# A change to a kernel

A Trainium2 kernel in raw Bass. Each change is traced through the code before it is run; then its result is given, and at the end why.

## The inputs

From the reference program:

~~~python
D_MODEL = 2048
BATCH = 1
SEQ = 256
DEPTH = 1
N_BRANCHES = 3
POOL_WINDOWS = (2, 4, 8, 16)
N_POOL_GROUPS = 4
POOL_DIM = D_MODEL // 2
POOL_GROUP_DIM = POOL_DIM // N_POOL_GROUPS
CONV_DIM = D_MODEL // 2
CONV_WIDTH = 3
N_HEADS = 8
HEAD_DIM = 128
N_KV_HEADS = 2
GROUP = N_HEADS // N_KV_HEADS
ATTN_DIM = N_HEADS * HEAD_DIM
IDX_HEADS = 16
IDX_DIM = 64
TOPK_MAX = 256
Q_BLOCK = 128
NUM_BUCKETS = 32
MAX_EXACT = NUM_BUCKETS // 2
MAX_DISTANCE = 128
BRANCH_DIM = D_MODEL // 2
MLP_HIDDEN = 4 * D_MODEL
NORM_EPS = 1e-6
IN_SPLITS = (POOL_DIM, CONV_DIM, CONV_DIM, CONV_DIM, ATTN_DIM, N_KV_HEADS * HEAD_DIM,
             N_KV_HEADS * HEAD_DIM, IDX_HEADS * IDX_DIM, IDX_DIM, IDX_HEADS)
IN_WIDTH = sum(IN_SPLITS)
CTX_LEN = 256
GRID_W = 64
ATT_W = (3 * D_MODEL) // 4
N_Q_HEADS = ATT_W // HEAD_DIM
N_KV_HEADS_2 = 4
Q_PER_KV = N_Q_HEADS // N_KV_HEADS_2
KV_W = N_KV_HEADS_2 * HEAD_DIM
FNET_W = D_MODEL // 4
N_FNET_GROUPS = 4
FNET_GROUP = FNET_W // N_FNET_GROUPS
def setup_inputs(seed=0):
    out = dict(first_inputs(seed))
    for name, value in second_inputs(seed + 1).items():
        if name != "x":
            out[name + "_2"] = value
    return out
def setup_inputs(seed=0):
    import zlib
    import numpy as np
    out = dict(_drawn_inputs(seed))
    spreads = {}
    factors = {'ctx_2': 5.758,
     'b_ada_2': 8.0,
     'norm_g_2': 8.0,
     'q_norm_g_2': 8.0,
     'k_norm_g_2': 8.0,
     'final_g_2': 5.563}
    for name, (base, spread) in spreads.items():
        noise = np.random.default_rng([zlib.crc32(name.encode()), seed]).standard_normal(out[name].shape)
        drawn = base * np.exp(spread * noise) if base else spread * noise
        out[name] = __import__('jax').numpy.asarray(drawn.astype(out[name].dtype))
    for name, factor in factors.items():
        out[name] = (out[name] * factor).astype(out[name].dtype)
    return out
~~~

## The kernel

This version passes the check below. Parts that the changes do not touch are left out, as marked.

~~~python
import math
from collections import defaultdict
from contextlib import ExitStack
import numpy as np
import concourse.bass as bass
from concourse import mybir
from concourse.alu_op_type import AluOpType as ALU
ACT = mybir.ActivationFunctionType
AX = mybir.AxisListType.X
F32 = mybir.dt.float32
F32R = mybir.dt.float32r
D = 2048
EPS = 1e-6
KC = 2
NRAW = 5
# ... lines 16 to 20 left out
def constants():
# ... lines 22 to 34 left out
    rs = np.tile(np.stack([-si, si], 2).reshape(256, 128), (1, 4))
    rc = rc.reshape(2, 128, 512).transpose(1, 0, 2).reshape(128, 1024)
    rs = rs.reshape(2, 128, 512).transpose(1, 0, 2).reshape(128, 1024)
# ... lines 38 to 41 left out
    cd = np.concatenate([np.cos(b), -np.sin(b)], 1) / math.sqrt(256 * 128)
    f = {"k_ident": np.eye(128), "k_recip": np.tile(1.0 / np.arange(1, 17), (128, 1)), "k_onehot": onehot, "k_cm": cm, "k_rc": rc, "k_rs": rs,
# ... lines 44 to 50 stand in the diff
        self.nkt, self.kt0, self.fresh = nkt, kt0, fresh
        self.w = w.rearrange("(k p) n -> p k n", p=128)[:, wk0:wk0 + nkt, :]
        self.n = sum(c[1] for c in cols)
class Steps:
    def __init__(self, sem):
        self.sem, self.n = sem, 0
    def up(self):
        self.n += 1
        return 1
def job_list(a):
    w_in, w_in2 = a["w_in"][0], a["w_in_2"][0]
# ... lines 62 to 69 stand in the diff
            Job("pool1", "W", "x0", w_in, blk(512), "pool", 1)]
    for b in range(2):
        jobs += [Job(f"cu{b}", "W", "x0", w_in, blk(1024 + 512 * b), "cu", b),
                 Job(f"cc{b}", "W", "x0", w_in, blk(2048 + 512 * b), "cc", b),
                 Job(f"cb{b}", "W", "x0", w_in, blk(3072 + 512 * b), "cb", b)]
    jobs += [Job("q0", "W", "x0", w_in, blk(4096), "copy"), Job("q1", "W", "x0", w_in, blk(4608), "copy")]
# ... lines 76 to 99 left out
    def pa(c):
# ... lines 101 to 104 left out
def program(nc, a, out, scratch_e, scratch_x):
    ctx = ExitStack()
    with ctx:
        ctx.enter_context(nc.allow_low_precision("float32 values are kept in two exact float32r parts"))
        jobs = job_list(a)
        chunks, of, given = [], {}, [0, 0]
        for i, j in enumerate(jobs):
            of[j.name] = j
            j.pair, j.first = i % 2, len(chunks)
            chunks += [(j, k) for k in range(0, j.nkt, KC)]
            j.end = len(chunks)
            j.before = given[j.pair]
            given[j.pair] += RELEASES[j.ep]
            j.after = given[j.pair]
        NQ = len(chunks)
# ... lines 120 to 126 stand in the diff
            ada_after[q].append(n)
            n += 1
        loads = []
        ada_at = {}
        for q in range(NQ):
# ... lines 132 to 135 left out
        pe_at, act_at, dve_at = defaultdict(list), defaultdict(list), defaultdict(list)
        def side(table, q, part, *arg):
            table[q].append((part, arg))
        side(pe_at, 5, "vectors_b")
        side(dve_at, 6, "vectors_b", 0)
        side(act_at, 6, "vectors_b")
        side(dve_at, 7, "vectors_b", 1)
        for u in range(2, 8):
            side(pe_at, u - 1, "turn_x", u)
# ... lines 145 to 150 stand in the diff
        for u in range(12):
            q = of["vw"].end + 1 + 4 * (u // 2)
            if u % 2 == 0:
                side(pe_at, q, "index_dots", u)
            side(act_at, q + 1, "index_relu", u)
            side(dve_at, q + 1 + 2 * (u % 2), "index_sum", u)
        for tt in range(2):
# ... lines 158 to 186 left out
        for tt in range(2):
            side(dve_at, of["wo3"].end + tt, "x1_add", tt)
        for tt in range(2):
# ... lines 190 to 203 left out
        for s, q0, n in ((1, of["wo0"].first + 9, 1), (2, of["kc"].first + 6, 2), (3, of["vc"].first + 7, 2)):
# ... lines 205 to 251 left out
        raw = [sb(f"raw{i}", [128, KC, 512]) for i in range(NRAW)]
# ... lines 253 to 263 left out
        whi, wlo = split_buffers("whi", 64), split_buffers("wlo", 192)
        op0_at = line(64)
        op0h, op0l = sb("op0h", [128, 16, 256], F32R), sb("op0l", [128, 16, 256], F32R)
        op1_at = line(64)
        op1h, op1l = sb("op1h", [128, 16, 256], F32R), sb("op1l", [128, 16, 256], F32R)
        tmp = [sb(f"tmp{i}", [128, 512]) for i in range(6)]
        ident = sb("ident", [128, 128])
        vat = sb("vat", [128, 112])
        vbt = sb("vbt", [128, 114])
        csil = sb("csil", [128, 32])
        abt = sb("abt", [128, 32, 2])
# ... lines 275 to 280 stand in the diff
        stat = sb("stat", [128, 420])
# ... lines 282 to 284 left out
        def bg(name, shape, kb, dt=F32):
            return at(name, shape, big + int(kb * 1024), dt)
        qb = bg("qb", [128, 8, 256], 0)
# ... lines 288 to 296 left out
        mk = bg("mk", [128, 2, 256], 26)
        mx = bg("mx", [128, 16, 256], 28)
        cu = bg("cu", [128, 4, 256], 32)
        pw = bg("pw", [128, 4, 2, 256], 36)
        junk0 = bg("junk0", [128, 2048], 36)
        cz = bg("cz", [128, 4, 258], 44)
        gt = [bg(f"gt{i}", [128, 4, 256], 44 + 4 * i) for i in range(2)]
        x0 = bg("x0", [128, 2, 2048], 52)
        yah, yal = bg("yah", [128, 8, 256], 52, F32R), bg("yal", [128, 8, 256], 60, F32R)
        cm = bg("cm", [128, 2, 256], 68)
        oneh = bg("oneh", [128, 384], 70)
        vst = bg("vst", [128, 128], 71.5)
# ... lines 309 to 344 left out
        def col(name, n=2):
            if name not in columns:
                columns[name] = used[0]
                used[0] += n
                assert used[0] <= 420
            return stat[:, columns[name]:columns[name] + n]
        bank = [ctx.enter_context(nc.psum_tensor(f"ps{i}", [128, 512], F32)) for i in range(8)]
        def pair_of(job):
            return bank[2 * job.pair], bank[2 * job.pair + 1]
        def half(ps):
            return ps[:, :].rearrange("p (k t) -> p k t", k=2)
        def sem(name):
            return ctx.enter_context(nc.semaphore("s_" + name))
        s_raw = [sem(f"raw{i}") for i in range(NRAW)]
        s_hi, s_lo, s_pe = sem("chunk_high"), sem("chunk_low"), sem("chunk_done")
        s_pair = [sem("pair0_read"), sem("pair1_read")]
        s_ada, s_adam, s_adav, s_a5 = sem("ada_block"), [sem("gate_summed0"), sem("gate_summed1")], sem("gate_added"), sem("gate_bias")
        s_adaq, s_adaf = sem("ada_quarters"), sem("ada_folded")
# ... lines 363 to 374 stand in the diff
        s_idx, s_idxr, s_idxs, s_mk = sem("index_dots"), sem("index_relu"), sem("index_sum"), sem("mask")
        s_v1 = sem("v1")
        s_winr, s_pwm, s_psc, s_phi, s_plo = sem("pool_window"), sem("pool_weight"), sem("pool_scaled"), sem("pool_high"), sem("pool_operand")
        s_cy, s_chi, s_clo = sem("conv_taps"), sem("conv_high"), sem("conv_operand")
# ... lines 379 to 404 left out
        norm_no = {v: i + 1 for i, v in enumerate(norms)}
        QK = ("kc", "k", "qq0", "qq1", "qq2")
        SILU = ("za0", "za1", "zb", "za2")
        ROWS = ("x0", "ctx", "x1", "x2")
        def norm_col(name, tt):
            w = 4 if name in QK else 1
            c = col(f"n_{name}{tt}", 2 * w)
            return c[:, 0:w], c[:, w:2 * w]
# ... lines 413 to 427 stand in the diff
                                         ("c_2", 16, "l (r c) -> (l r) c"), ("c_ctx_2", 16, "(r c) -> r c")):
                        sp.dma_start(vsu[r0:r0 + n, :], a[name] if pat is None else a[name].rearrange(pat, c=128)).then_inc(s_vb, 16)
                        r0 += n
                    sp.dma_start(vsu[82:114, :], a["b_ada_2"][:, 0:4096].rearrange("l (r c) -> (l r) c", c=128)).then_inc(s_vb, 16)
                if i >= NRAW:
                    was, mm = loads[i - NRAW]
                    if was == "w":
                        sp.wait_ge(s_lo, mm + 1)
                    else:
                        sp.wait_ge(s_ada, mm + 1)
# ... lines 438 to 461 left out
        def _(pool):
            def rstd(name, tt):
                r = norm_no[name, tt]
                dst = norm_col(name, tt)[1]
                pool.wait_ge(s_var, r)
                pool.tensor_tensor(dst, dst, mhalf[:, 0:dst.shape[-1]], ALU.pow).then_inc(s_rstd, 1)
            def ada_sum(j):
                g = gbc[:, 512 * (j - 8):512 * (j - 7)]
                pool.wait_ge(s_ada, 8 * j + 8)
                pool.partition_all_reduce(tmp[4 + j % 2][:, :], tmp[4 + j % 2][:, :], 128, bass.bass_isa.ReduceOp.add).then_inc(s_adam[j % 2], 1)
                pool.wait_ge(s_a5, 32)
                pool.wait_ge(s_adam[j % 2], 1 + (j - 8) // 2)
# ... lines 474 to 481 stand in the diff
            pool.dma_start(gqk[:, 0, :], a["q_norm_g_2"].partition_broadcast(128).rearrange("p a n -> p (a n)")).then_inc(s_gqk, 16)
            pool.dma_start(gqk[:, 1, :], a["k_norm_g_2"].partition_broadcast(128).rearrange("p a n -> p (a n)")).then_inc(s_gqk, 16)
# ... lines 484 to 491 stand in the diff
                           bass.AP(scratch_e.tensor, 8 * SKEW, [[384, 8], [0, 128], [1, 384]])).then_inc(s_skew, 16)
# ... lines 493 to 496 left out
            pool.dma_start(g1b[:, :], a["norm_gains"][0, 1:2, :].partition_broadcast(128).rearrange("p a n -> p (a n)")).then_inc(s_g1b, 16)
            for i in range(4):
                t, c = i // 2, 1024 * (i % 2)
                pool.wait_ge(s_pe, of["g20"].first + 8 + 6 * i)
                pool.dma_start(X[:, t, c:c + 1024], a["x"][0, 128 * t:128 * t + 128, c:c + 1024]).then_inc(s_xr, 16)
            for i in range(4):
                t, c = i // 2, 1024 * (i % 2)
                pool.wait_ge(s_pe, of["g23"].end + 2 * i)
# ... lines 505 to 544 left out
            for i in range(4):
                t, c = i // 2, 1024 * (i % 2)
                pool.wait_ge(s_pe, of["pa0"].first + 4 * i)
# ... lines 548 to 550 left out
            pool.wait_ge(s_pe, of["pa3"].end)
            pool.dma_start(fgb[:, :], a["final_g_2"].partition_broadcast(128)).then_inc(s_fgb, 16)
            ada_sum(11)
            rstd("x3", 0)
            rstd("x3", 1)
# ... lines 556 to 567 stand in the diff
                    for tt in range(2):
                        mm = pe.transpose(bank[4 + kt % 4][:, 128 * tt:128 * tt + 128], x0[:, tt, 128 * kt:128 * kt + 128], ident[:, :])
                    mm.then_inc(s_turn0, 1)
            def turn_x(u):
                s, kp = u // 8, u % 8
                if s == 0:
                    turn_x0(u)
                    return
                src = (None, ctxs, macc, macc)[s]
                ps = bank[4 + u % 4]
                if kp == 0:
                    pe.wait_ge(s_rows, 2 * s)
                if kp >= 4:
                    pe.wait_ge(s_turned, u - 11)
                elif kp == 0 and s == 1:
                    pe.wait_ge(s_ya, 8)
                    pe.wait_ge(s_acol, 1)
                elif s == 2:
                    pe.wait_ge(s_turned, u - 11)
                elif kp == 0 and s == 3:
                    pe.wait_ge(s_qkr, 2)
                for i in range(4):
# ... lines 590 to 595 stand in the diff
            def bias_row():
                pe.wait_ge(s_oneh, 16)
                pe.wait_ge(s_relb, 16)
                pe.wait_ge(s_oper, 8)
                pe.matmul(bank[4][0:8, 0:384], a5[0:32, 0:8], oneh[0:32, :], start=True, stop=True).then_inc(s_erow, 1)
            def ada_fold():
                pe.wait_ge(s_adaq, 16)
                pe.matmul(bank[6][:, 0:256], foldm[:, :], quart[:, :, :, :], start=True, stop=True).then_inc(s_adaf, 1)
            def index_dots(u):
                tt, _, i = units[u]
                nh, nk = (2, 256) if tt else (4, 128)
                if u == 0:
                    pe.wait_ge(s_pair[of["qi0"].pair], of["qi0"].after)
                    pe.wait_ge(s_pair[of["qi1"].pair], of["qi1"].after)
# ... lines 610 to 620 left out
            def pool_weight(g):
# ... lines 622 to 723 left out
            def fourier_d(g):
                pe.wait_ge(s_ftr, g + 1)
                if g:
                    pe.wait_ge(s_fv, g)
                for i in range(2):
# ... lines 729 to 735 stand in the diff
                if job.x in ("x0", "ctx", "x1", "x2"):
                    pe.wait_ge(s_oper, 8 * ("x0", "ctx", "x1", "x2").index(job.x) + k // 2 + 1)
                elif job.x == "pool":
                    pe.wait_ge(s_plo, k // 2 + 1)
                elif job.x == "conv":
                    pe.wait_ge(s_clo, k // 2 + 1)
                elif job.x == "ya":
# ... lines 743 to 753 left out
            def chunk(q, tts=(0, 1), half=None):
                job, k = chunks[q]
                banks = pair_of(job)
                xh, xl = hi_of[job.x], lo_of[job.x]
                h, l = whi[job.mode][q % NSPL], wlo[job.mode][q % NSPL]
                if k == 0 and job.before:
                    pe.wait_ge(s_pair[job.pair], job.before)
                elif job.name == "qi1" and k == 0:
# ... lines 762 to 767 stand in the diff
                    if q == 0:
                        pe.wait_ge((s_lo0, s_lo)[kk], 1)
                        pe.wait_ge((s_oper0, s_oper)[kk], 1)
                    ka, first, last = job.kt0 + k + kk, k + kk == 0, k + kk == job.nkt - 1
# ... lines 772 to 789 left out
                if half == 0:
                    if q == NQ - 1:
                        mm.then_inc(s_o2half, 1)
                elif 1 in tts:
                    mm.then_inc(s_pe, 1)
                elif q == NQ - 1:
                    mm.then_inc(s_o2first, 1)
            def warm(n):
# ... lines 798 to 812 stand in the diff
                    parts[name](*arg)
                chunk(q)
            for q in range(NQ - NSPL, NQ):
                chunk(q, (0,))
            for half in range(2):
                for q in range(NQ - NSPL, NQ):
# ... lines 819 to 824 stand in the diff
                act.wait_ge(s_raw[i], v)
                if q >= NSPL:
                    act.wait_ge(s_pe, q - NSPL + 1)
                act.activation(whi[job.mode][q % NSPL][:, :, 0:job.n], raw[i][:, :, 0:job.n], ACT.Copy).then_inc(s_hi, 1)
            def square(src, junk, name, tt):
                act.activation(junk, src[:, tt, :], ACT.Square, accum_out=norm_col(name, tt)[0]).then_inc(s_sumsq, 1)
            def ctx_square(tt):
                act.wait_ge(s_ctxin[tt], 32)
                if tt:
                    act.wait_ge(s_sumsq, 3)
                square(ctxs, ctxj[:, :], "ctx", tt)
            def x1_square(tt):
                act.wait_ge(s_x1, tt + 1)
                square(X, macc[:, tt, :], "x1", tt)
# ... lines 839 to 848 stand in the diff
                    turn_x0(u)
                    return
                ps, tm = bank[4 + u % 4], tmp[2 + u % 2]
                act.wait_ge(s_turn, u - 7)
                if kp >= 2:
                    act.wait_ge(s_oper, u - 1)
                if u == 8:
                    act.wait_ge(s_acol, 1)
                elif u == 24:
                    act.wait_ge(s_dnsq, 8)
                for j in range(2):
                    kt = 2 * kp + j
                    scale = (None, acol[:, kt, 1:2], vat[:, 32 + kt:33 + kt], acol[:, kt, 0:1])[s]
                    bias = (0.0, abt[:, kt, 1:2], 0.0, abt[:, kt, 0:1])[s]
                    i = act.activation(tm[:, 256 * j:256 * j + 256], ps[:, 256 * j:256 * j + 256], ACT.Identity, bias=bias, scale=scale)
                i.then_inc(s_turned, 1)
            def vectors_b():
                act.wait_ge(s_vbt, 1)
                act.activation(csil[:, :], vbt[:, 50:82], ACT.Sigmoid).then_inc(s_csig, 1)
            def index_relu(u):
# ... lines 869 to 872 left out
            def pool_scale(g):
# ... lines 874 to 876 left out
                for dt in range(2):
                    c = 2 * g + dt
                    act.activation(tmp[5][:, 256 * dt:256 * dt + 256], bank[7][:, 256 * dt:256 * dt + 256], ACT.Copy,
                                   scale=vbt[:, c:c + 1]).then_inc(s_psc, 1)
# ... lines 881 to 894 left out
            def scale_qk(s, tt):
                job, rs = of[QK[s]], norm_col(QK[s], tt)[1]
# ... lines 897 to 912 left out
            def softmax2_exp(h):
                e = h % 2
                for tt in range(2):
# ... lines 916 to 919 left out
                    act.activation(tmp[2 * e + tt][:, :], bank[4 + 2 * e + tt][:, :], ACT.Exp, bias=st[:, 1:2], scale=ATT_SCALE,
                                   accum_out=st[:, 2:3]).then_inc(s_exp2, 1)
            def turn2(h):
                e = h % 2
                for tt in range(2):
                    act.wait_ge(s_tr2, 2 * h + tt + 1)
                    act.activation(tmp[2 * e + tt][:, :], bank[4 + 2 * e + tt][:, :], ACT.Copy).then_inc(s_trr2, 1)
            def values2(h):
                act.wait_ge(s_atv, h + 1)
                act.activation(op1h[:, h, :], tmp[4 + h % 2][:, 0:256], ACT.Copy).then_inc(s_ahi, 1)
            def fourier_t(g):
# ... lines 931 to 935 left out
                act.activation(tmp[4][:, :], bank[6][:, :], ACT.Copy).then_inc(s_ftr, 1)
# ... lines 937 to 948 stand in the diff
            def ep_kk(job, b0, b1):
                act.activation(kt1[:, :, :], half(b0), ACT.Copy).then_inc(s_pair[job.pair], 1)
                act.activation(kid[:, :], b1[:, 0:256], ACT.Copy).then_inc(s_pair[job.pair], 1)
            def ep_vw(job, b0, b1):
                for tt, b in ((0, b0), (1, b1)):
                    act.activation(v1[:, tt, :], b[:, 0:256], ACT.Copy).then_inc(s_v1, 1)
            def ep_pool(job, b0, b1):
                for i, b in ((0, b0), (1, b1)):
                    act.activation(pu[job.arg][:, 2 * i:2 * i + 2, 8:264], half(b), ACT.Copy).then_inc(s_pair[job.pair], 1)
            def ep_cu(job, b0, b1):
                if job.arg:
                    act.wait_ge(s_pair[of["cb0"].pair], of["cb0"].after)
                for i, b in ((0, b0), (1, b1)):
                    act.activation(cu[:, 2 * i:2 * i + 2, :], half(b), ACT.Copy).then_inc(s_pair[job.pair], 1)
# ... lines 963 to 1031 left out
            def ep_qk(job, b0, b1):
                s = QK.index(job.name)
                t1 = (tmp[4], tmp[5]) if s == 0 else (rot[0], rot[1])
                for tt, b in ((0, b0), (1, b1)):
                    ss = norm_col(job.name, tt)[0]
# ... lines 1037 to 1074 left out
            def ep_o2(job, b0, b1):
                c = job.arg
                for tt in range(2):
                    if c == 3 and tt == 1:
                        for i in range(2):
                            act.wait_ge(s_o2v, 8 + i)
                            act.activation(tmp[3][:, 256 * i:256 * i + 256], X2[:, 1, 1536 + 256 * i:1792 + 256 * i], ACT.Square,
                                           accum_out=col("x3_halves")[:, i:i + 1]).then_inc(s_o2sq, 1)
                        break
                    act.wait_ge(s_o2v, 2 * c + tt + 1)
                    act.activation(tmp[2 * (c % 2) + tt][:, :], X2[:, tt, 512 * c:512 * c + 512], ACT.Square,
                                   accum_out=ss_all[:, 2, tt, c:c + 1]).then_inc(s_o2sq, 1)
                if c == 3:
                    act.wait_ge(s_rstd, norm_no["x3", 1])
                    act.wait_ge(s_o2g, 6)
                    x = X2[:, 1, 0:768]
# ... lines 1091 to 1110 stand in the diff
                if q + AHEAD < NQ:
                    high(q + AHEAD)
                if q in ends and ends[q].ep in eps:
                    if q < NQ - 1:
                        act.wait_ge(s_pe, q + 1)
                    eps[ends[q].ep](ends[q], *pair_of(ends[q]))
        @block.vector
# ... lines 1118 to 1124 stand in the diff
                x, h = raw[landed["w", q][0]][:, :, 0:job.n], whi[job.mode][q % NSPL][:, :, 0:job.n]
                v.wait_ge(s_hi, q + 1)
                v.tensor_tensor(wlo[job.mode][q % NSPL][:, :, 0:job.n], x, h.bitcast(F32), ALU.subtract).then_inc(s_lo, 1)
# ... lines 1128 to 1157 left out
            def variance(name, tt, n):
                ss, rs = norm_col(name, tt)
# ... lines 1160 to 1167 left out
            def low_x0(u, j):
                k = 2 * u + j
                v.wait_ge(s_x0hi, k + 1)
                i = v.scalar_tensor_tensor(op0l[:, k, :], bank[4 + k % 4][:, 0:256], vat[:, k:k + 1], op0h[:, k, :].bitcast(F32), ALU.mult, ALU.subtract)
                if j:
                    i.then_inc(s_oper, 1)
                elif u == 0:
                    i.then_inc(s_oper0, 1)
            def turn_x(u):
                if u < 8:
                    low_x0(u, 0)
                    low_x0(u, 1)
                    return
                s, k = u // 8, 2 * (u % 8)
                h, l, x = (op0h, hch)[s == 1][:, k:k + 2, :], (op0l, hcl)[s == 1][:, k:k + 2, :], half(tmp[2 + u % 2])
                if u == 8:
                    v.wait_ge(s_pe, of["b23"].end)
                v.wait_ge(s_turned, u - 7)
# ... lines 1186 to 1191 stand in the diff
                    v.tensor_copy(vbt[:, :], bank[3][:, 128:242]).then_inc(s_vbt, 1)
                else:
# ... lines 1194 to 1196 left out
            def bias_row():
                v.wait_ge(s_erow, 1)
                v.tensor_copy(erow[0:8, :], bank[4][0:8, 0:384]).then_inc(s_erow_v, 1)
            def index_sum(u):
                tt, par, i = units[u]
                nh, nk = (2, 256) if tt else (4, 128)
                s, first = sc[:, tt, 0:nk], u in (0, 8)
# ... lines 1204 to 1222 left out
            def top_rounds(tt, r):
# ... lines 1224 to 1241 left out
            def pool_window(g):
# ... lines 1243 to 1263 left out
            def pool_low(g):
                v.wait_ge(s_phi, g + 1)
                v.tensor_tensor(op1l[:, 2 * g:2 * g + 2, :], half(tmp[5]), op1h[:, 2 * g:2 * g + 2, :].bitcast(F32), ALU.subtract).then_inc(s_plo, 1)
            def conv_taps(b, c):
# ... lines 1268 to 1383 left out
            def values2(h):
# ... lines 1385 to 1395 left out
                v.tensor_tensor(op1l[:, h, :], tm[:, 0:256], op1h[:, h, :].bitcast(F32), ALU.subtract).then_inc(s_att, 1)
            def fourier_d(g):
# ... lines 1398 to 1405 left out
                v.tensor_tensor(tmp[5][:, 0:128], bank[7][:, 0:128], tmp[5][:, 256:384], ALU.add).then_inc(own.sem, own.up())
                v.tensor_tensor(tmp[5][:, 128:256], bank[7][:, 0:128], tmp[5][:, 256:384], ALU.subtract).then_inc(own.sem, own.up())
                v.wait_ge(own.sem, own.n)
# ... lines 1409 to 1420 stand in the diff
            def ep_vw(job, b0, b1):
# ... lines 1422 to 1424 left out
            def ep_cc(job, b0, b1):
# ... lines 1426 to 1429 left out
                for i, b in ((0, b0), (1, b1)):
                    v.tensor_tensor(cz[:, 2 * i:2 * i + 2, 2:258], half(b), cu[:, 2 * i:2 * i + 2, :], ALU.mult).then_inc(s_pair[job.pair], 1)
# ... lines 1432 to 1566 left out
            def ep_o2_last(job, b0, b1):
                v.wait_ge(s_adav, 4)
                tm, x, y = tmp[2], X2[:, 0, 1536:2048], tmp[0]
                pre, rs = norm_col("x3", 0)
# ... lines 1571 to 1592 left out
                v.tensor_scalar(X2[:, 0, 0:1536], X2[:, 0, 0:1536], rs, None, ALU.mult).then_inc(s_fin, 1)
                ss = col("x3_halves")
                pre, rs = norm_col("x3", 1)
                v.wait_ge(s_o2sq, 8)
                v.tensor_scalar(pre, ss[:, 0:1], pre, None, ALU.add).then_inc(own.sem, own.up())
                v.wait_ge(own.sem, own.n)
                v.wait_ge(s_pe, job.end)
                columns(1)
                v.wait_ge(s_o2sq, 9)
                v.tensor_scalar(rs, ss[:, 1:2], pre, 1.0 / D, ALU.add, ALU.mult).then_inc(s_var, 1)
                v.wait_ge(s_rstd, norm_no["x3", 1])
                v.wait_ge(s_o2g, 9)
                v.tensor_scalar(X2[:, 1, 1536:2048], tmp[1][:, :], rs, None, ALU.mult).then_inc(s_fin, 1)
# ... lines 1606 to 1641 stand in the diff
                if q + AHEAD < NQ:
                    low(q + AHEAD)
                    for i in ada_after[q + AHEAD]:
                        ada(i)
                if q == NQ - 1:
                    ep_o2_last(ends[q], *pair_of(ends[q]))
                elif q in ends and ends[q].ep in eps:
                    v.wait_ge(s_pe, q + 1)
# ... lines 1650 to 1669 left out
~~~

## The check

Each version is built for the chip and then run in the instruction-level simulator with its race detector on. The run must end, and the outputs must be finite and agree with the reference within bounds. A version can fail by a data race, a semaphore race, a deadlock, NaN or inf, wrong values, a read of memory that it has not written, or a refusal by the build. The simulator fills memory that was never written with NaN and refuses most reads of bytes that still belong to an earlier tile.

## Change 1, to the kernel above

~~~diff
--- before.py
+++ after.py
@@ -44,7 +44,7 @@
          "k_cs": cs, "k_cd": cd}
     return {n: np.ascontiguousarray(v, dtype=np.float32) for n, v in f.items()}
 RELEASES = {"copy": 2, "kk": 2, "vw": 2, "pool": 2, "cu": 2, "cc": 2, "cb": 2, "gate": 4, "br": 2, "wo": 2, "up": 2, "dn": 2,
-            "qk": 2, "v": 2, "silu": 2, "gate2": 4, "pb": 2, "pa": 2, "o2": 2}
+            "qi": 2, "qk": 2, "v": 2, "silu": 2, "gate2": 4, "pb": 2, "pa": 2, "o2": 2}
 class Job:
     def __init__(self, name, mode, x, w, cols, ep, arg=None, nkt=16, kt0=0, wk0=0, fresh=False):
         self.name, self.mode, self.x, self.cols, self.ep, self.arg = name, mode, x, cols, ep, arg
@@ -62,8 +62,8 @@
     wbr, wg = a["w_branch"][0], a["w_gate"][0]
     def blk(c0):
         return [(c0, 512)]
-    jobs = [Job("qi0", "W", "x0", w_in, blk(5632), "copy", fresh=True),
-            Job("qi1", "W", "x0", w_in, blk(6144), "copy"),
+    jobs = [Job("qi0", "W", "x0", w_in, blk(5632), "qi", fresh=True),
+            Job("qi1", "W", "x0", w_in, blk(6144), "qi"),
             Job("kk", "W", "x0", w_in, [(5120, 256), (6656, 64), (6656, 64)], "kk"),
             Job("vw", "T", "x0", w_in, [(5376, 256), (6720, 16)], "vw"),
             Job("pool0", "W", "x0", w_in, blk(0), "pool", 0),
@@ -120,7 +120,7 @@
         ends = {j.end - 1: j for j in jobs}
         ada_after = defaultdict(list)
         n = 0
-        for q in (list(range(of["qi1"].first + 2, of["vw"].first, 3)) + list(range(of["pool0"].first, NQ, 3)))[:13] + list(range(of["q0"].first + 2, NQ, 3))[:51]:
+        for q in (list(range(of["qi1"].first + 5, of["vw"].first, 3)) + list(range(of["pool0"].first, NQ, 3)))[:13] + list(range(of["q0"].first + 2, NQ, 3))[:51]:
             ada_after[q].append(n)
             n += 1
         for q in list(range(of["ga1"].first + 3, NQ, 3))[:31] + [of["ga1"].first + 99]:
@@ -145,6 +145,17 @@
         for u in range(3, 8):
             side(act_at, u - 2, "turn_x", u)
             side(dve_at, u - 2, "turn_x", u)
+        for tt in range(2):
+            side(act_at, 4 + tt, "x0_square", tt)
+            side(dve_at, 4 + tt, "x0_var", tt)
+        side(dve_at, 7, "x0_diagonal")
+        side(pe_at, 8, "x0_spread")
+        side(dve_at, 9, "x0_spread")
+        side(dve_at, 9, "scale_qi", 0)
+        side(dve_at, 17, "scale_qi", 1)
+        for p in range(8):
+            side(act_at, of["qi1"].first + 2 + p, "x0_high", p)
+            side(dve_at, of["qi1"].first + 3 + p, "x0_low", p)
         side(pe_at, 7, "bias_row")
         side(dve_at, 8, "bias_row")
         units = [(1, par, i) for i in range(4) for par in range(2)] + [(0, par, i) for i in range(2) for par in range(2)]
@@ -275,6 +286,7 @@
         acol = sb("acol", [128, 16, 2])
         quad = sb("quad", [128, 4])
         a5 = tmp[5]
+        spread, diagonal, ones = tmp[4][:, 0:256], tmp[4][:, 256:512], tmp[5][:, 128:256]
         gqk = sb("gqk", [128, 2, 128])
         mhalf = sb("mhalf", [128, 4])
         recip = sb("recip", [128, 16])
@@ -363,12 +375,15 @@
         s_acol = sem("ada_columns")
         s_dve = sem("dve_step")
         s_const = sem("pool_constants")
-        s_x = [sem(f"x_rows{i}") for i in range(2)]
+        s_x = [sem(f"x_columns{i}") for i in range(4)]
         s_va, s_vb, s_ident = sem("vectors_a"), sem("vectors_b"), sem("ident")
         s_vst, s_vat, s_vsu, s_vbt, s_csig, s_csil = sem("va_turned"), sem("vat"), sem("vb_turned"), sem("vbt"), sem("c_sigmoid"), sem("c_silu")
         s_cm, s_gqk, s_oneh, s_relb, s_pm, s_pw = sem("cm"), sem("gqk"), sem("oneh"), sem("rel_bias"), sem("recip"), sem("pw")
         s_sumsq, s_var, s_rstd, s_rows = sem("row_squares"), sem("variance"), sem("rstd"), sem("rows_normed")
-        s_x0n, s_x0a, s_o2first = sem("x0_rows_normed"), sem("x0_rows_scaled"), sem("o2_first_rows")
+        s_o2first = sem("o2_first_rows")
+        s_ones, s_diag, s_spread, s_rb = sem("ones"), sem("x0_diagonal"), sem("x0_spread"), sem("x0_spread_read")
+        s_xsum, s_xn, s_xnhi, s_xnop = sem("x0_parts_summed"), sem("x0_normed"), sem("x0_normed_high"), sem("x0_operand")
+        s_hi0 = sem("chunk_high_first")
         s_zero, s_turn0, s_x0hi, s_oper0, s_lo0 = sem("zeros"), sem("x_turned_first"), sem("x0_high"), sem("x_operand_first"), sem("chunk_low_first")
         s_turn, s_turned, s_oper = sem("x_turned"), sem("x_scaled"), sem("x_operand")
         s_skew, s_erow, s_erow_v, s_erow_w, s_bt = sem("bias_copies"), sem("bias_row"), sem("bias_row_read"), sem("bias_row_stored"), sem("bias_table")
@@ -413,15 +428,15 @@
         block = ctx.enter_context(nc.Block())
         @block.sync
         def _(sp):
-            def rows_of(x, tt):
-                return a[x][0, 128 * tt:128 * tt + 128, :]
-            for t in range(2):
-                sp.dma_start(x0[:, t, :], rows_of("x", t)).then_inc(s_x[t], 16)
+            x_columns = a["x"][0].rearrange("(t p) c -> p t c", p=128)
+            def columns_of_x(j):
+                sp.dma_start(x0[:, :, 512 * j:512 * j + 512], x_columns[:, :, 512 * j:512 * j + 512]).then_inc(s_x[j], 16)
+            columns_of_x(0)
             sp.dma_start(ident[:, :], a["k_ident"]).then_inc(s_ident, 16)
-            sp.dma_start(vst[0:64, :], a["norm_gains"].rearrange("l g (r c) -> (l g r) c", c=128)).then_inc(s_va, 16)
-            sp.dma_start(vst[64:112, :], a["b_gate"].rearrange("l g (r c) -> (l g r) c", c=128)).then_inc(s_va, 16)
             for i, (kind, m) in enumerate(loads):
-                if i == 4:
+                if 2 <= i <= 4:
+                    columns_of_x(i - 1)
+                if i == 5:
                     r0 = 0
                     for name, n, pat in (("pool_scale", 8, "l (r c) -> (l r) c"), ("conv_w", 24, "l k (r c) -> (l k r) c"),
                                          ("norm_g_2", 16, "l (r c) -> (l r) c"), ("q_norm_g_2", 1, None), ("k_norm_g_2", 1, None),
@@ -474,8 +489,6 @@
                 pool.tensor_tensor(g, g, tmp[4 + j % 2][:, :], ALU.add).then_inc(s_adav, 1)
             pool.memset(mhalf[:, :], -0.5).then_inc(s_const, 1)
             pool.wait_ge(s_const, 1)
-            rstd("x0", 0)
-            rstd("x0", 1)
             pool.wait_ge(s_raw[0], 16)
             pool.dma_start(oneh[0:32, :], a["k_onehot"]).then_inc(s_oneh, 16)
             pool.dma_start(cm[:, :, :], a["k_cm"].rearrange("p (t s) -> p t s", t=2)).then_inc(s_cm, 16)
@@ -484,8 +497,19 @@
             pool.dma_start(recip[:, :], a["k_recip"]).then_inc(s_pm, 16)
             pool.dma_start(a5[0:32, 0:8], a["rel_bias"]).then_inc(s_relb, 16)
             pool.dma_start(pw[:, :, :, :], a["pool_w"].rearrange("l g (c p) d -> p (l g) c d", p=128)).then_inc(s_pw, 16)
+            rstd("x0", 0)
+            rstd("x0", 1)
             pool.wait_ge(s_erow_v, 1)
             pool.dma_start(bass.AP(scratch_e.tensor, 8 * SKEW, [[384, 8], [1, 384]]), erow[0:8, :]).then_inc(s_erow_w, 16)
+            pool.wait_ge(s_rb, 1)
+            for p in range(8):
+                x = half(tmp[2 + p % 2])
+                pool.wait_ge(s_pe, of["qi1"].first + p + 1)
+                if p >= 2:
+                    pool.wait_ge(s_xnop, p - 1)
+                pool.tensor_tensor(x, op0h[:, 2 * p:2 * p + 2, :].bitcast(F32), op0l[:, 2 * p:2 * p + 2, :].bitcast(F32), ALU.add).then_inc(s_xsum, 1)
+                pool.wait_ge(s_xsum, p + 1)
+                pool.tensor_tensor(x, x, spread.unsqueeze(1).broadcast_to([128, 2, 256]), ALU.mult).then_inc(s_xn, 1)
             pool.wait_ge(s_pe, of["pool1"].first)
             pool.wait_ge(s_erow_w, 16)
             pool.dma_start(bass.AP(scratch_e.tensor, 0, [[SKEW, 8], [513, 128], [1, 384]]),
@@ -556,12 +580,7 @@
         @block.tensor
         def _(pe):
             def turn_x0(u):
-                if u == 1:
-                    pe.wait_ge(s_vat, 1)
-                if u in (2, 3):
-                    pe.wait_ge(s_x0a, 1)
-                else:
-                    pe.wait_ge(s_x0n, (3, 4, 0, 0, 6, 6, 6, 6)[u])
+                pe.wait_ge(s_x[u // 2], 16)
                 if u >= 2:
                     pe.wait_ge(s_oper, u - 1)
                 for kt in (2 * u, 2 * u + 1):
@@ -590,6 +609,11 @@
                     kt, tt = 2 * kp + i // 2, i % 2
                     mm = pe.transpose(ps[:, 128 * i:128 * i + 128], src[:, tt, 128 * kt:128 * kt + 128], ident[:, :])
                 mm.then_inc(s_turn, 1)
+            def x0_spread():
+                pe.wait_ge(s_ones, 1)
+                pe.wait_ge(s_diag, 1)
+                pe.wait_ge(s_oper, 8)
+                pe.matmul(bank[6][:, 0:256], ones, diagonal, start=True, stop=True).then_inc(s_spread, 1)
             def vectors_b():
                 pe.wait_ge(s_vb, 128)
                 pe.transpose(bank[3][:, 128:242], vsu[0:114, :], ident[0:114, 0:114]).then_inc(s_vsu, 1)
@@ -729,7 +753,7 @@
                     x = tmp[4][:, :].rearrange("p (e c t) -> p e c t", e=2, c=2)[:, :, i, :]
                     mm = pe.matmul(bank[7][:, 0:256], cdt[:, i, :], x, start=i == 0, stop=i == 1)
                 mm.then_inc(s_fd, 1)
-            parts = {"turn_x": turn_x, "vectors_b": vectors_b, "bias_row": bias_row, "ada_fold": ada_fold, "index_dots": index_dots, "pool_weight": pool_weight,
+            parts = {"turn_x": turn_x, "x0_spread": x0_spread, "vectors_b": vectors_b, "bias_row": bias_row, "ada_fold": ada_fold, "index_dots": index_dots, "pool_weight": pool_weight,
                      "scores1": scores1, "turn1": turn1, "values1": values1, "turn_x": turn_x,
                      "turn_qk": turn_qk, "scores2": scores2, "turn2": turn2, "values2": values2, "fourier_t": fourier_t, "fourier_d": fourier_d}
             def operand_wait(job, k):
@@ -762,6 +786,8 @@
                     pe.wait_ge(s_vbt, 1)
                 if job.fresh and q:
                     operand_wait(job, k)
+                elif job.name == "kk":
+                    pe.wait_ge(s_xnop, k // 2 + 1)
                 if q:
                     pe.wait_ge(s_lo, q + 1)
                 for kk in range(KC):
@@ -798,15 +824,14 @@
                 for i in range(n):
                     pe.matmul(bank[3][:, 0:256], tmp[0][:, 0:128], tmp[0][:, 0:256], start=True, stop=True)
             pe.wait_ge(s_zero, 1)
-            warm(12)
+            warm(4)
             pe.wait_ge(s_ident, 16)
             pe.wait_ge(s_va, 32)
-            pe.transpose(bank[7][:, 0:112], vst[0:112, :], ident[0:112, 0:112]).then_inc(s_vst, 1)
-            warm(4)
+            pe.transpose(bank[2][:, 0:112], vst[0:112, :], ident[0:112, 0:112]).then_inc(s_vst, 1)
             turn_x(0)
-            warm(1)
+            warm(2)
             turn_x(1)
-            warm(1)
+            warm(2)
             assert not any(pe_at[q] for q in range(NQ - NSPL, NQ))
             for q in range(NQ - NSPL):
                 for name, arg in pe_at[q]:
@@ -819,6 +844,20 @@
                     chunk(q, (1,), half)
         @block.scalar
         def _(act):
+            act.dma_start(vst[0:64, :], a["norm_gains"].rearrange("l g (r c) -> (l g r) c", c=128)).then_inc(s_va, 16)
+            act.dma_start(vst[64:112, :], a["b_gate"].rearrange("l g (r c) -> (l g r) c", c=128)).then_inc(s_va, 16)
+            def high_first(kk):
+                act.wait_ge(s_raw[0], 16)
+                act.activation(whi["W"][0][:, kk, :], raw[0][:, kk, :], ACT.Copy).then_inc((s_hi0, s_hi)[kk], 1)
+            def x0_square(tt):
+                if tt:
+                    act.wait_ge(s_sumsq, 1)
+                for j in range(2):
+                    act.wait_ge(s_x[j], 16)
+                act.activation(junk0[:, 0:1024], x0[:, tt, 0:1024], ACT.Square, accum_out=col("x0_parts")[:, tt:tt + 1]).then_inc(s_sumsq, 1)
+            def x0_high(p):
+                act.wait_ge(s_xn, p + 1)
+                act.activation(op0h[:, 2 * p:2 * p + 2, :], half(tmp[2 + p % 2]), ACT.Copy).then_inc(s_xnhi, 1)
             def high(q):
                 job, k = chunks[q]
                 i, v = landed["w", q]
@@ -839,10 +878,14 @@
             def x2_square(tt):
                 act.wait_ge(s_x2, tt + 1)
                 square(X, macc[:, tt, :], "x2", tt)
+            def turn_x0_part(kt):
+                if kt == 0:
+                    act.wait_ge(s_vat, 1)
+                act.wait_ge(s_turn0, kt + 1)
+                act.activation(op0h[:, kt, :], bank[4 + kt % 4][:, 0:256], ACT.Identity, scale=vat[:, kt:kt + 1]).then_inc(s_x0hi, 1)
             def turn_x0(u):
-                for kt in (2 * u, 2 * u + 1):
-                    act.wait_ge(s_turn0, kt + 1)
-                    act.activation(op0h[:, kt, :], bank[4 + kt % 4][:, 0:256], ACT.Identity, scale=vat[:, kt:kt + 1]).then_inc(s_x0hi, 1)
+                turn_x0_part(2 * u)
+                turn_x0_part(2 * u + 1)
             def turn_x(u):
                 s, kp = u // 8, u % 8
                 if s == 0:
@@ -937,12 +980,12 @@
             def fourier_d(g):
                 act.wait_ge(s_fv, g + 1)
                 act.activation(op1h[:, 12 + g, :], tmp[5][:, 0:256], ACT.Copy).then_inc(s_fhi, 1)
-            parts = {"vectors_b": vectors_b, "ctx_square": ctx_square, "x1_square": x1_square, "x2_square": x2_square, "turn_x": turn_x, "index_relu": index_relu,
+            parts = {"x0_square": x0_square, "x0_high": x0_high, "vectors_b": vectors_b, "ctx_square": ctx_square, "x1_square": x1_square, "x2_square": x2_square, "turn_x": turn_x, "index_relu": index_relu,
                      "pool_scale": pool_scale, "softmax1_exp": softmax1_exp,
                      "turn1": turn1, "values1": values1, "scale_qk": scale_qk, "turn_qk": turn_qk, "softmax2_exp": softmax2_exp, "turn2": turn2,
                      "values2": values2, "fourier_t": fourier_t, "fourier_d": fourier_d, "split_kc": split_kc}
             def ep_copy(job, b0, b1):
-                c = {"qi0": 0, "qi1": 4, "q0": 0, "q1": 4}[job.name]
+                c = {"q0": 0, "q1": 4}[job.name]
                 if job.name == "q0":
                     act.wait_ge(s_idx, 12)
                 act.activation(qb[:, c:c + 2, :], half(b0), ACT.Copy).then_inc(s_pair[job.pair], 1)
@@ -1091,20 +1134,14 @@
                     act.activation(x, x, ACT.Copy, scale=norm_col("x3", 1)[1]).then_inc(s_fina, 1)
             eps = {"copy": ep_copy, "kk": ep_kk, "vw": ep_vw, "pool": ep_pool, "cu": ep_cu, "cb": ep_cb, "gate": ep_gate, "br": ep_br,
                    "wo": ep_wo, "up": ep_up, "dn": ep_dn, "qk": ep_qk, "v": ep_v, "silu": ep_silu, "gate2": ep_gate2, "pa": ep_pa, "o2": ep_o2}
-            for t in range(2):
-                act.wait_ge(s_x[t], 16)
-                if t:
-                    act.wait_ge(s_sumsq, 1)
-                act.activation(junk0[:, 0:1024], x0[:, t, 0:1024], ACT.Square, accum_out=col("x0_parts")[:, t:t + 1]).then_inc(s_sumsq, 1)
-            for i in range(3):
-                high(i)
-                if i == 0:
-                    act.wait_ge(s_vat, 1)
-                turn_x(i)
-                if i == 1:
-                    act.wait_ge(s_rstd, 2)
-                    x = x0[:, 1, 512:1024]
-                    act.activation(x, x, ACT.Copy, scale=norm_col("x0", 1)[1]).then_inc(s_x0a, 1)
+            turn_x0_part(0)
+            high_first(0)
+            turn_x0_part(1)
+            high_first(1)
+            turn_x(1)
+            high(1)
+            turn_x(2)
+            high(2)
             for q in range(NQ):
                 for name, arg in act_at[q]:
                     parts[name](*arg)
@@ -1118,7 +1155,7 @@
         def _(v):
             own = Steps(s_dve)
             def low_first(kk):
-                v.wait_ge(s_hi, 1)
+                v.wait_ge((s_hi0, s_hi)[kk], 1)
                 v.tensor_tensor(wlo["W"][0][:, kk, :], raw[0][:, kk, :], whi["W"][0][:, kk, :].bitcast(F32), ALU.subtract).then_inc((s_lo0, s_lo)[kk], 1)
             def low(q):
                 job = chunks[q][0]
@@ -1186,6 +1223,32 @@
                 v.tensor_copy(h, x).then_inc(own.sem, own.up())
                 v.wait_ge(own.sem, own.n)
                 v.tensor_tensor(l, x, h.bitcast(F32), ALU.subtract).then_inc(s_oper, 1)
+            def x0_var(tt):
+                part, (ss, rs), x = col("x0_parts")[:, tt:tt + 1], norm_col("x0", tt), x0[:, tt, 1024:2048]
+                for j in (2, 3):
+                    v.wait_ge(s_x[j], 16)
+                v.tensor_tensor_reduce(junk0[:, 1024:2048], x, x, 1.0, D * EPS, ALU.mult, ALU.add, ss).then_inc(own.sem, own.up())
+                v.wait_ge(own.sem, own.n)
+                v.wait_ge(s_sumsq, tt + 1)
+                v.tensor_scalar(rs, part, ss, 1.0 / D, ALU.add, ALU.mult).then_inc(s_var, 1)
+            def x0_diagonal():
+                v.wait_ge(s_rstd, 2)
+                for tt in range(2):
+                    op = v.tensor_scalar(diagonal[:, 128 * tt:128 * tt + 128], ident[:, :], norm_col("x0", tt)[1], None, ALU.mult)
+                op.then_inc(s_diag, 1)
+            def x0_spread():
+                v.wait_ge(s_spread, 1)
+                v.tensor_copy(spread, bank[6][:, 0:256]).then_inc(s_rb, 1)
+                v.wait_ge(s_rb, 1)
+            def scale_qi(n):
+                job = of[f"qi{n}"]
+                v.wait_ge(s_pe, job.end)
+                for i, b in enumerate(pair_of(job)):
+                    c = 4 * n + 2 * i
+                    v.tensor_tensor(qb[:, c:c + 2, :], half(b), spread.unsqueeze(1).broadcast_to([128, 2, 256]), ALU.mult).then_inc(s_pair[job.pair], 1)
+            def x0_low(p):
+                v.wait_ge(s_xnhi, p + 1)
+                v.tensor_tensor(op0l[:, 2 * p:2 * p + 2, :], half(tmp[2 + p % 2]), op0h[:, 2 * p:2 * p + 2, :].bitcast(F32), ALU.subtract).then_inc(s_xnop, 1)
             def vectors_b(step):
                 if step == 0:
                     v.wait_ge(s_vsu, 1)
@@ -1409,12 +1472,12 @@
                 v.tensor_tensor(tmp[5][:, 0:256], tmp[5][:, 0:256], zs[:, 12 + g, :], ALU.mult).then_inc(s_fv, 1)
                 v.wait_ge(s_fhi, g + 1)
                 v.tensor_tensor(op1l[:, 12 + g, :], tmp[5][:, 0:256], op1h[:, 12 + g, :].bitcast(F32), ALU.subtract).then_inc(s_four, 1)
-            parts = {"vectors_b": vectors_b, "bias_row": bias_row, "index_sum": index_sum, "top_rounds": top_rounds, "pool_window": pool_window, "pool_low": pool_low, "conv_taps": conv_taps,
+            parts = {"x0_var": x0_var, "x0_diagonal": x0_diagonal, "x0_spread": x0_spread, "scale_qi": scale_qi, "x0_low": x0_low, "vectors_b": vectors_b, "bias_row": bias_row, "index_sum": index_sum, "top_rounds": top_rounds, "pool_window": pool_window, "pool_low": pool_low, "conv_taps": conv_taps,
                      "softmax1_max": softmax1_max, "softmax1_scale": softmax1_scale, "values1": values1, "fold_map": fold_map, "ada_quarters": ada_quarters,
                      "ada_columns": ada_columns, "row_var": row_var, "row_norm": row_norm, "turn_x": turn_x, "x1_add": x1_add, "mlp_add": mlp_add,
                      "turn_qk": turn_qk, "split_kc": split_kc, "rotate": rotate, "softmax2_max": softmax2_max, "softmax2_scale": softmax2_scale, "values2": values2, "fourier_d": fourier_d}
             def ep_copy(job, b0, b1):
-                c = {"qi0": 2, "qi1": 6, "q0": 2, "q1": 6}[job.name]
+                c = {"q0": 2, "q1": 6}[job.name]
                 if job.name == "q0":
                     v.wait_ge(s_idx, 12)
                 v.tensor_copy(qb[:, c:c + 2, :], half(b1)).then_inc(s_pair[job.pair], 1)
@@ -1606,36 +1669,18 @@
                 v.tensor_scalar(X2[:, 1, 768:1536], X2[:, 1, 768:1536], rs, None, ALU.mult).then_inc(s_fin, 1)
             eps = {"copy": ep_copy, "vw": ep_vw, "cc": ep_cc, "cb": ep_cb, "br": ep_br, "wo": ep_wo, "up": ep_up, "dn": ep_dn, "qk": ep_qk,
                    "silu": ep_silu, "pb": ep_pb, "pa": ep_pa, "o2": ep_o2}
-            def x0_var(tt):
-                part, (ss, rs), x = col("x0_parts")[:, tt:tt + 1], norm_col("x0", tt), x0[:, tt, 1024:2048]
-                v.wait_ge(s_x[tt], 16)
-                v.tensor_tensor_reduce(junk0[:, 1024:2048], x, x, 1.0, D * EPS, ALU.mult, ALU.add, ss).then_inc(own.sem, own.up())
-                v.wait_ge(own.sem, own.n)
-                v.wait_ge(s_sumsq, tt + 1)
-                v.tensor_scalar(rs, part, ss, 1.0 / D, ALU.add, ALU.mult).then_inc(s_var, 1)
-            def x0_norm(tt, c0, c1):
-                x = x0[:, tt, c0:c1]
-                v.wait_ge(s_rstd, tt + 1)
-                v.tensor_scalar(x, x, norm_col("x0", tt)[1], None, ALU.mult).then_inc(s_x0n, 1)
             v.memset(tmp[0][:, 0:256], 0.0).then_inc(s_zero, 1)
-            x0_var(0)
-            x0_norm(0, 0, 512)
-            x0_var(1)
-            x0_norm(0, 512, 1024)
+            v.memset(ones, 1.0).then_inc(s_ones, 1)
             v.wait_ge(s_vst, 1)
-            v.tensor_copy(vat[:, :], bank[7][:, 0:112]).then_inc(s_vat, 1)
-            x0_norm(1, 0, 256)
+            v.tensor_copy(vat[:, :], bank[2][:, 0:112]).then_inc(s_vat, 1)
+            low_x0(0, 0)
             low_first(0)
-            x0_norm(1, 256, 512)
-            low_x0(0, 0)
+            low_x0(0, 1)
             low_first(1)
-            low_x0(0, 1)
+            turn_x(1)
             low(1)
-            turn_x(1)
+            turn_x(2)
             low(2)
-            turn_x(2)
-            x0_norm(0, 1024, 2048)
-            x0_norm(1, 1024, 2048)
             for q in range(NQ):
                 for name, arg in dve_at[q]:
                     parts[name](*arg)
~~~

### Trace

1. Inventory, in diff order.
- RELEASES gains "qi": 2; jobs qi0 and qi1 take ep "qi".
- The first ada slot moves from qi1.first+2 to qi1.first+5.
- Side tables gain x0_square, x0_var, x0_diagonal, x0_spread, scale_qi, x0_high, x0_low.
- `spread` and `diagonal` are halves of tmp[4]; `ones` is tmp[5][:,128:256].
- Semaphores: s_x becomes four column semaphores; s_x0n and s_x0a go; s_ones, s_diag, s_spread, s_rb, s_xsum, s_xn, s_xnhi, s_xnop, s_hi0 arrive.
- Sync: x0 is loaded by 512-column blocks at start and at i=2,3,4; vsu moves to i==5; the vst loads move to ACT.
- Pool: rstd("x0",0/1) moves from before the constant loads to after the pw load; an eight-trip loop rewrites tmp[2]/tmp[3].
- PE: turn_x0 waits on s_x; x0_spread writes bank[6]; vst is transposed into bank[2], not bank[7]; job kk waits on s_xnop.
- ACT: high_first, x0_square on junk0 at q=4,5, x0_high, a new prologue.
- DVE: low_first uses s_hi0, x0_var moves to q=4,5, new parts, a new prologue.

2. Numbering. Each nkt=16 job has 8 chunks: qi0 0..7, qi1 8..15, kk 16..23. qi0 uses banks 0,1 and qi1 uses banks 2,3.

3. Start of x0. PE turn_x0(u) waits `s_x[u // 2]`. u=0,1 read columns 0..511, which is block 0. u=2 covers kt 4,5, columns 512..767, block 1; u=7 covers 1792..2047, block 3. Each semaphore has one DMA and reaches 16. Blocks 1..3 are issued at i=2..4, before any `i >= NRAW` wait, so no loop forms there.

4. Prologue banks. kt 0..3 use banks 4..7. u=2 reuses banks 4,5 after `pe.wait_ge(s_oper, u - 1)` = 1, raised by low_x0(0,1). The vst transpose is in bank[2], read by DVE into vat. Does qi1 overwrite bank[2] too early? Its branch waits `s_vbt >= 1`, raised by a later DVE copy, and DVE is a strict FIFO. PE itself also waits for s_oper, which follows s_vat. Warm matmuls write bank[3], another bank. This is ordered.

5. Chunk 0. high_first(0) raises s_hi0 and high_first(1) raises s_hi; low_first waits for the matching one. s_hi gets one increment for chunk 0, then high(1) makes 2, agreeing with `s_hi, q + 1`. PE takes s_lo0/s_oper0, then s_lo/s_oper. Counts agree.

6. Does DVE know that ident landed when x0_diagonal reads it? It waited for s_vst, raised by a PE transpose after `pe.wait_ge(s_ident, 16)`. That covers it. `ones` goes to PE through s_ones, and rel_bias fills only a5[0:32,0:8], columns 0..7, apart from columns 128..255.

7. Spread. PE x0_spread at q=8 waits s_oper 8, so bank[6] (kt=14) has been read. ones.T @ diagonal gives rstd[t] on every partition for 256 tokens. DVE copies it at q=9 to `spread`. Operands are fp32 [128,128] and [128,256], within one bank.

8. Second operand loop. Pool p=0 waits s_pe 9 (chunk 8 done with op0 slices 0,1), and p=7 waits s_pe 16. p>=2 waits s_xnop p-1 before reusing tmp[2+p%2]. x0_high(p) at ACT q=10+p waits s_xn p+1; x0_low(p) at DVE q=11+p waits s_xnhi p+1; kk chunk k waits s_xnop k//2+1. For p=7, DVE at q=18 passes scale_qi(1) at 17, which needs only s_pe 16. PE needs s_xnop 1 at chunk 16, produced by DVE q=11. No cycle appears. Pool operands are all in SBUF, and bank reads for scale_qi are on DVE with one PSUM input, both legal.

9. Does ada touch tmp[4] before spread is last read? The body of ada is left out, as is AHEAD, so the printed lines do not decide the early blocks. ada_sum for tmp[4+j%2] concerns j>=8, waiting for s_ada 72 or more, far later.

10. Removed ordering on Pool. The waits that went with the moved rstd calls are `pool.wait_ge(s_var, 1)` and 2. Before, s_var 2 meant that both x0_var calls and, through s_sumsq, both ACT squares had finished writing junk0. Which later DMA depended on that? Layout: `pw = bg("pw", [128, 4, 2, 256], 36)` is 2048 floats, 8192 bytes, at 36..44 KiB. `junk0 = bg("junk0", [128, 2048], 36)` is also 8192 bytes at 36..44 KiB. They are the same bytes, and no hunk moves either.

11. Pool's order now: memset, `s_const`, `pool.wait_ge(s_raw[0], 16)`, oneh, cm, gqk twice, recip, a5, pw DMA, then rstd. All these lines are printed contiguously; the only wait before the pw load is on raw[0]. s_raw[0] is raised by a sync load and says nothing about junk0.

12. Other side: `act.activation(junk0[:, 0:1024], ...)` at ACT q=4,5 waits for s_x[0], s_x[1], and s_sumsq for tt=1. DVE's `tensor_tensor_reduce(junk0[:, 1024:2048], ...)` at q=4,5 waits for s_x[2], s_x[3]. Could something earlier have waited for s_pw? The early ACT, DVE and PE work printed uses s_vat, s_turn0, s_hi, s_lo, s_oper; s_pw is needed first by pool_weight, much later. The later bias_row wait on s_relb names another DMA, issued before pw's, and an earlier DMA's completion says nothing of a later one's even on one queue. So the pw write and both junk0 writes are unordered.

13. Follow the values as well. pw is issued once raw[0] lands, while the squares come after several chunks. The usual result is that pw arrives first and squares then overwrite it, leaving pool weights of x squared. The unordered writes at q=4 come earlier than any read of pw.

14. Remaining: vst (71.5 KiB) and oneh (70..71.5 KiB) do not overlap. x0 ends at 68 KiB, where cm starts. scale_qi gives two s_pair increments per job, matching RELEASES.

15. Weighing. The arithmetic and semaphore counts of the deferred normalisation hold. The moved rstd pair leaves the pw DMA unordered with ACT and DVE writes to identical bytes on every schedule, and the detector should report this first. The forecast is a data race.

Verdict before the run: it fails with a data race (chance of passing: 4 in 100).

### Result

The version failed with a data race.

~~~text
RaceCondition: Single-core race (core 0)
WRITE(junk0_108) without proper synchronization with prior op WRITE(pw_107) that updates s_pw to 16, but this WRITE only waited on s_pw >= 0. The prior op is SDMA packets on SWDGE queue 0 (qPoolDynamic) engines 0,1,2,3,4,5,6,7,8,9,10,11,12,13,14,15 (#6 on engine 0).
Prior Instruction I-1943 :  PL DMACopy out=[dt.float32@pw_107_set:[[2048, 128], [256, 8], [1, 256]]] in=[dt.float32@in_pool_w_set:[[256, 128], [32768, 8], [1, 256]]] queue=qPoolDynamic mode=Copy oob_is_err=True cce_op=AluOpType.bypass single_packet=False ant_dge_precooked=False  update:S[s_pw]+=16
Current Instruction I-19262 : ACT Activation wait:S[s_x_columns1]>=16 out=[dt.float32@junk0_108_set:[[2048, 128], [1, 1024]], dt.float32@stat_90_set+108:[[420, 128], [1, 1]]] in=[dt.float32@x0_112_set:[[4096, 128], [1, 1024]], 0, 1, 0] func=ActivationFunctionType.Square  update:S[s_row_squares]++1
~~~

## Trying a fix

Steps 10 to 12 found this: the ACT Square into junk0_108 (I-19262) is unordered with the pw_107 DMA (I-1943), which raises s_pw. The DMA must follow s_var 2, which covers both halves of both junk0 passes; moving the rstd pair above it supplies that without delaying the other constants.

~~~diff
--- before.py
+++ after.py
@@ -497,7 +497,7 @@
             pool.dma_start(recip[:, :], a["k_recip"]).then_inc(s_pm, 16)
             pool.dma_start(a5[0:32, 0:8], a["rel_bias"]).then_inc(s_relb, 16)
-            pool.dma_start(pw[:, :, :, :], a["pool_w"].rearrange("l g (c p) d -> p (l g) c d", p=128)).then_inc(s_pw, 16)
             rstd("x0", 0)
             rstd("x0", 1)
+            pool.dma_start(pw[:, :, :, :], a["pool_w"].rearrange("l g (c p) d -> p (l g) c d", p=128)).then_inc(s_pw, 16)
             pool.wait_ge(s_erow_v, 1)
             pool.dma_start(bass.AP(scratch_e.tensor, 8 * SKEW, [[384, 8], [1, 384]]), erow[0:8, :]).then_inc(s_erow_w, 16)
~~~

The second rstd waits for s_var 2, raised after DVE's reductions and, through s_sumsq 2, after ACT's squares, so pw lands last. No wait or count is added: Pool already had to pass these waits before serving bias_row and the spread loop, and nothing early needs s_pw, so no deadlock appears. The remaining risk is a fault that the early race hid, mainly in left-out ada code or the uses of tmp[4]. Chance of passing: 85 in 100.

The patched version passed the check.

The run confirms that with Pool's `rstd` pair ahead of the `pw` load the whole check passes; the patched version was not run on a chip. The patch cures the fault and gives up issuing that load before the row squares are done. "The DMA must follow s_var 2" is too strong: disjoint bytes for `junk0` would also do. "nothing early needs s_pw" and the value 2 rest on left-out lines (`pool_weight`, `norms`).

## Why change 1 failed

Two buffers placed at one offset of the overlay are safe only while each one's writes are ordered against the other's uses, as `big` and `bg` give no protection of their own. Before the change the `s_var` waits inside `rstd` gave that order.

A chip could be harmed too: the Trainium skill's DMA page makes the completion semaphore the ordering a kernel has, and the squares wait for no `s_pw`. Squares landing after the load would replace pool weights (not run).

The trace in hindsight. The forecast of the trace was right. Steps 10 to 12 decided it. The message confirms an ACT square of `x0` into `junk0`; it prints no q, but its `x0` operand has no offset, which is `tt` = 0, and `side` puts that square at q = 4.

Step 11 is false in "the only wait before the pw load is on raw[0]": `pool.wait_ge(s_const, 1)` also stands there, as the step's own list shows. It does not order `junk0` either.

Step 10's values 1 and 2 for `s_var` rest on the left-out `norms`. Step 12's "needed first by pool_weight" guesses at a left-out body; the message's `s_pw >= 0` settles that ACT had not waited. Step 9 stayed open on `ada`; the patched version's pass leaves no checker complaint there. Step 13's wrong pool weights are likely but not run; in the patched version the load comes after the squares, though the bytes are still shared.

To carry over. When a wait is moved past a DMA issue, compare the bytes that the DMA reads and writes with every buffer whose bytes overlap them, and find what still orders each write against the other uses of those bytes.
